# A change to a kernel

A Trainium2 kernel in raw Bass. Each change is traced through the code before it is run; then its result is given, and at the end why.

## The inputs

From the reference program:

~~~python
D_MODEL = 1024
BATCH = 1
SEQ = 256
DEPTH = 2
DEC_BATCH = 8
DEC_SEQ = 4
PAST_LEN = 2048
PAGE_SIZE = 128
GLA_HEADS = 4
GLA_DK = 64
GLA_DV = 128
GLA_RANK = 16
GLA_TAU = 16.0
GLA_CHUNK = 64
GMLP_GROUPS = 4
GMLP_WIDTH = 512
GMLP_CHUNK = 128
CONV_WIDTH = 512
CONV_K = 31
SWA_HEADS = 8
SWA_KV_HEADS = 2
SWA_GROUP = SWA_HEADS // SWA_KV_HEADS
SWA_HEAD_DIM = 64
WINDOW = 128
ROPE_DIM = SWA_HEAD_DIM // 4
ROPE_THETA = 500000.0
N_BRANCH = 4
BRANCH_WIDTH = 512
FFN_HIDDEN = ((8 * D_MODEL // 3 + 255) // 256) * 256
IN_SPLITS = (GLA_HEADS * GLA_DK, GLA_HEADS * GLA_DK, GLA_HEADS * GLA_DV, GLA_HEADS * GLA_DV, GLA_RANK,
             GMLP_WIDTH, GMLP_WIDTH, CONV_WIDTH, CONV_WIDTH,
             SWA_HEADS * SWA_HEAD_DIM, SWA_KV_HEADS * SWA_HEAD_DIM, SWA_KV_HEADS * SWA_HEAD_DIM)
IN_COLS = sum(IN_SPLITS)
NORM_EPS = 1e-6
LN_EPS = 1e-5
kernel_name = "hybrid_gla_gmlp_conv_swa_step"
~~~

The reference program's inputs, by name, type and shape:

~~~text
x_prompt: float32 [1, 256, 1024]
x_sample: float32 [8, 4, 1024]
state_gla: float32 [2, 8, 4, 64, 128]
state_conv: float32 [2, 8, 30, 512]
cache_swa_k: float32 [2, 8, 128, 2, 64]
cache_swa_v: float32 [2, 8, 128, 2, 64]
norm1_g: float32 [2, 1024]
w_in: float32 [2, 1024, 4368]
b_in: float32 [2, 4368]
w_alpha2: float32 [2, 16, 256]
b_alpha: float32 [2, 256]
gla_norm_g: float32 [2, 128]
gmlp_ln_g: float32 [2, 512]
gmlp_ln_b: float32 [2, 512]
w_spatial: float32 [2, 4, 128, 128]
b_spatial: float32 [2, 4, 128]
conv_w: float32 [2, 31, 512]
conv_b: float32 [2, 512]
conv_ln_g: float32 [2, 512]
conv_ln_b: float32 [2, 512]
q_norm_g: float32 [2, 64]
k_norm_g: float32 [2, 64]
sinks: float32 [2, 8]
w_gate: float32 [2, 1024, 4096]
b_gate: float32 [2, 4096]
w_branch: float32 [2, 4, 512, 1024]
w_out: float32 [2, 1024, 1024]
norm2_g: float32 [2, 1024]
w_gate_up: float32 [2, 1024, 5632]
w_down: float32 [2, 2816, 1024]
~~~

## The kernel

This version passes the check below. Parts that the changes do not touch are left out, as marked.

~~~python
import math
from contextlib import ExitStack
import concourse.bass as bass
import numpy as np
from concourse import mybir
DEPTH, D_MODEL, SEQ, DEC_B, DEC_T, PAST = 2, 1024, 256, 8, 4, 2048
WIN, HD, CONV_K, CONV_W = 128, 64, 31, 512
FFN = 2816
IN_COLS = 4368
P = 128
TS = DEC_B * DEC_T
T = SEQ + TS
KC = D_MODEL // P
HC = FFN // P
NSEG = SEQ // 64
HIST = CONV_K - 1
EXT = DEC_T + HIST
NEG = -1.0e30
C_A, C_G, D_Q, D_K, D_V, A_Q, A_K, A_V, A_R, B_U, B_V = 0, 4, 8, 12, 13, 14, 16, 18, 22, 26, 30
NZ = 34
RING = 4
UNIT = P
SLOT = KC * UNIT
DOWN_UNITS = (6, 8, 8)
# ... lines 25 to 30 left out
BLOCKS = DN0 + 3 * KC
TZ, TG = 0, NZ
TB = TG + 4 * KC
TO = TB + 4 * KC
TU = TO + KC
TD = TU + 2 * HC
TILES = TD + KC
C_TILES = 8
LO_ON_VECTOR = ((0, 1, 2, 3, 4, 5, 10), (0, 1, 2, 10))
LO_SWITCH = BR0 + RING
def lo_on_vector(g):
    l, b = divmod(g, BLOCKS)
    return b >= LO_SWITCH or b in LO_ON_VECTOR[l]
LO_AT = []
for _g in range(DEPTH * BLOCKS):
    LO_AT.append(1 + sum(1 for _h in range(_g) if lo_on_vector(_h) == lo_on_vector(_g)))
PER_BANK = [TB // 2 + (TILES - TB) // 4] * 2 + [(TILES - TB) // 4] * 2
assert TB % 2 == 0 and (TILES - TB) % 4 == 0 and (TU - TB) % 4 == 0
_cols, PARAM_AT = 0, {}
for _name, _n in (("b_in", NZ), ("b_gate", 4 * KC), ("norm1", KC), ("norm2", KC), ("b_alpha", 2), ("gla_g", 1),
                  ("gmlp_g", 4), ("gmlp_b", 4), ("conv_w", 4 * CONV_K), ("conv_b", 4), ("conv_g", 4),
                  ("conv_lb", 4), ("q_g", 1), ("k_g", 1), ("sink", 18), ("b_lr", 1)):
    PARAM_AT[_name] = _cols
    _cols += _n
PARAMS = _cols
CONST_AT, _cols = {}, 0
for _name, _n in (("ones", P), ("eps6", 1), ("eps5", 1), ("heads", TS), ("of_head", P), ("ident", P), ("upper", P), ("band", 2 * P),
                  ("new", 2 * (P + TS)), ("seg", T), ("cos", T), ("sin", T),
                  ("gla", 64), ("gla_s", TS), ("of_b", 4 * DEC_B), ("of_4", 2), ("rep", TS), ("spread", P)):
    CONST_AT[_name] = _cols
    _cols += _n
CONSTS = _cols
STEP = dict(
    chunk1=44, chunk2=45, chunk3=46, gla_spread=53, n1_sums=0, n1_rstd=0, n1_sums0=3, n1_rstd0=3, c_gate0=12,
    lr_sums=8, c_gate=8, qk_sq=14, qk_sums=14, qk_rstd=3, qk_turned=15, scores0=25, tok_copied=27, scores1=9,
    exp0=20, exp1=25, probs_turned=21, probs_copied=31, prompt_pv=26, prompt_od=25, smp_scores=27, conv0=35,
    conv1=48, exp_s=33, probs_s_turned=35, probs_s_copied=32, smp_pv=26, smp_od=36, decay_in=24, decay_log=22,
    v_copied=40, decay_exp=35, att_in=41, k_copied=43, gelu=46, chunks=43, smp_old=33, old_out=44, smp_out=47,
    gla_o=37, cv_mean=49, cv_sq=50, smp_update0=57, smp_update1=58, gla_sums=52, gla_rstd=52, cv_var=39, r_silu=54,
    c_silu=56, a_parts=51, gates0=60, gm_mean=60, gm_sq=61, gm_var=63, gv_done=64, gv_turned=65, gv_copied=68,
    mixed=68, gates1=62, gates2=63, gates3=72, gm_add=1, gm_centre=6, gm_add2=0, gm_scale=2, w_bd=3, b_out=68,
    in1=66, in2=66, in3=73, v_turn=3, k_turn=42, probs1_turned=0)
CONV_RUNS = (8, 1, 0, 2, 5, 2, 0, 2, 4, 1, 12, 3, 4, 3, 1, 4, 6, 5, 2, 4, 9, 10, 8, 9, 10, 7, 3, 8, 2, 0, 3, 5,
             2, 0, 5, 1, 0, 11, 2, 4, 2, 3, 6, 5, 0, 6, 7, 4, 13, 0, 11, 13, 7, 3)
STORES_PER_LAYER = 9
ORDER = (0, 3, 2, 1)
FIRST = SLOT // 2
UNSCALED = 5
X_SPLIT = KC - 1
FIRST_CONSTS = CONST_AT["heads"]
WARM_UP = 27
CONSTS_AT = 6
GLA_BANKS = (2, 3, 6, 7)
TURN = [(p + 8) % 16 if p < 16 else p for p in range(32)]
BRANCH_IN = ((A_R, "a_out"), (D_Q, "prompt_od"), (C_A, "c_out"), (B_U, "b_out"))
SPLIT_STEPS = {"in1": 1, "in2": 2, "in3": 3}
def bank_of(t):
    return t % 2 if t < TB else (t - TB) % 4
def turn_of(t):
    return t // 2 if t < TB else (t - TB) // 4 + (TB // 2 if bank_of(t) < 2 else 0)
def trunk_program(nc, dram):
    f32, f32r = mybir.dt.float32, mybir.dt.float32r
    ACT, ALU, AX = mybir.ActivationFunctionType, mybir.AluOpType, mybir.AxisListType
    ctx = ExitStack()
    with ctx:
        def sb(name, cols, dt=f32):
            return ctx.enter_context(nc.sbuf_tensor(name, [P, *cols], dt))
        def sem(name):
            return ctx.enter_context(nc.semaphore(name))
        over_at = -(-nc.sbuf_base // 32) * 32
        sb("over", [(NZ + 4 * KC) * T + 8])
        zg = nc.alloc_sbuf_tensor_at("zg", [P, NZ + 4 * KC, T], f32, offset=over_at)
        h_hi = nc.alloc_sbuf_tensor_at("h_hi", [P, HC, T], f32r, offset=over_at)
        h_lo = nc.alloc_sbuf_tensor_at("h_lo", [P, HC, T], f32r, offset=over_at + 4 * HC * T)
        zg_r = nc.alloc_sbuf_tensor_at("zg_r", [P, NZ + 4 * KC, T], f32r, offset=over_at)
        a_hi, a_lo = zg_r[:, C_G:C_G + 4, :], zg_r[:, A_V:A_V + 4, :]
        warm_up = zg_r[:, NZ + 4 * KC - 1, :]
        m_hi, m_lo = zg_r[:, 2 * HC:2 * HC + KC, :], zg_r[:, 2 * HC + KC:2 * HC + 2 * KC, :]
        raw = sb("raw", [RING, SLOT])
        w_hi, w_lo = sb("w_hi", [RING, SLOT], f32r), sb("w_lo", [RING, SLOT], f32r)
        x = sb("x", [KC, T])
        x_hi, x_lo = sb("x_hi", [KC, T], f32r), sb("x_lo", [KC, T], f32r)
        z, gate = zg[:, 0:NZ, :], zg[:, NZ:NZ + 4 * KC, :]
        work = sb("work", [6144])
        kv = sb("kv", [2048])
        prm = sb("prm", [PARAMS])
        cst = sb("cst", [CONSTS])
        w_lr = sb("w_lr", [KC, 32])
        w_a2 = sb("w_a2", [2 * P])
        w_sp = sb("w_sp", [4, P])
        b_sp = sb("b_sp", [4, P])
        w_bd = sb("w_bd", [4 * TS])
        hist_p = sb("hist_p", [4, SEQ + HIST])
        hist_s = sb("hist_s", [4, DEC_B, EXT])
        qz = sb("qz", [4, T])
        attz = sb("attz", [4, 2, P])
        vt = sb("vt", [2, P])
        vs = sb("vs", [2, P])
        small = sb("small", [5, 18])
        rs = sb("rs", [T])
        lr = sb("lr", [T])
        rs_m = sb("rs_m", [T])
        q_smp = sb("q_smp", [DEC_B, TS])
        state = sb("state", [2, P])
        ps = ctx.enter_context(nc.psum_tensor("ps", [P, 8, 512], f32))
        def p(name, i=0, n=1):
            at = PARAM_AT[name] + i
            return prm[:, at:at + n]
        def c(name, n=None, i=0):
            at = CONST_AT[name] + i
            return cst[:, at:at + (n or P)]
        added = work[:, 5760:5760 + T]
        sq = work[:, 0:KC * T].rearrange("p (c t) -> p c t", t=T)
        sq5 = work[:, 0:5 * T].rearrange("p (c t) -> p c t", t=T)
        r5 = work[:, 5 * T:10 * T].rearrange("p (c t) -> p c t", t=T)
        prob = work[:, 0:3072]
        prob_t = work[:, 3072:6144]
        prob0 = prob[:, 0:1024].rearrange("p (h k) -> p h k", k=P)
        prob1 = prob[:, 1024:3072].rearrange("p (h k) -> p h k", k=2 * P)
        prob0_t = prob_t[:, 0:1024]
        prob1_t = prob_t[:, 1024:3072].rearrange("p (a n) -> p a n", a=2)
        c_free = zg[:, C_G:C_G + 4, :].rearrange("p a t -> p (a t)")
# ... lines 153 to 177 left out
        def taps_of(k):
            a = hist_s[:, k, :, 0:DEC_T]
            return bass.AP(tensor=a.tensor, offset=a.offset, ap=[*a.ap, [1, CONV_K]])
# ... lines 181 to 190 left out
        squares = sem("squares")
# ... lines 192 to 200 left out
        zeroed = sem("zeroed")
        stored, cached, y_out = sem("stored"), sem("cached"), sem("y_out")
        ev = {}
        def E(name):
            if name not in ev:
                ev[name] = sem(name)
            return ev[name]
        def steps_of(place):
            def at(step):
                while place[0] < STEP[step]:
                    yield
            return at
        def branch_part(k):
            if k < 4:
                return a_hi[:, k, :], a_lo[:, k, :]
            return x_hi[:, k_slot(KC + k), :], x_lo[:, k_slot(KC + k), :]
        block = ctx.enter_context(nc.Block())
        def slot_free(eng, g):
            if g >= RING:
                eng.wait_ge(blocks_done, g - RING + 1)
        def wait_block(eng, l, b):
            eng.wait_ge(blocks_done, l * BLOCKS + b + 1)
        def wait_lo(eng, g):
            eng.wait_ge(lo_dve if lo_on_vector(g) else lo_pool, LO_AT[g])
        def wait_drained(eng, l, t):
            eng.wait_ge(bank_free[bank_of(t)], l * PER_BANK[bank_of(t)] + turn_of(t) + 1)
        def bank_wait(eng, l, t):
            before = l * PER_BANK[bank_of(t)] + turn_of(t)
            if before:
                eng.wait_ge(bank_free[bank_of(t)], before)
        XN, BR, MG, N2, NX = 0, KC, 3 * KC, 4 * KC, 5 * KC
        def x_part_at(l, k):
            return X_SPLIT + l * (6 * KC) + (k + 1)
        def x_piece(i):
            return dram["x"].rearrange("p (h c t) -> p h c t", h=4, t=T)[:, i]
        @block.sync
        def _(sp):
            def row(name, i):
                return dram[name][i:i + 1].rearrange("a p n -> (a p) n")
            def load(src, g, units):
                slot = g % RING
                if g >= RING:
                    wait_lo(sp, g - RING)
                sp.dma_start(raw[:, slot, 0:units * UNIT], src).then_inc(raw_in[slot], 16)
            def params(l):
                sp.dma_start(prm[:, :], row("params", l)).then_inc(prm_in, 16)
            def params0(at, to):
                sp.dma_start(prm[:, at:to], row("params", 0)[:, at:to])\
                    .then_inc(raw0_in if at == norm1 else prm_in, 16)
# ... lines 250 to 326 left out
        def _(pe):
            place = [0]
            at = steps_of(place)
            def hi_mm(out, slot, u, rh, rl, start):
                wh = w_hi[:, slot, u * UNIT:(u + 1) * UNIT]
                pe.matmul(out, wh, rh, start=start, stop=False)
                pe.matmul(out, wh, rl, start=False, stop=False)
            def lo_mm(out, slot, u, rh, stop):
                return pe.matmul(out, w_lo[:, slot, u * UNIT:(u + 1) * UNIT], rh, start=False, stop=stop)
            def split_mm(out, slot, u, rh, rl, start, stop):
                hi_mm(out, slot, u, rh, rl, start)
                return lo_mm(out, slot, u, rh, stop)
            def four_rows(bank, i, src):
                for j in range(4):
                    mm = pe.matmul(ps[TS * j:TS * j + TS, bank, i * P:(i + 1) * P], src, c("ident"), start=True, stop=True)
                return mm
            def sum_of(bank, src, event):
                pe.matmul(ps[:, bank, 0:T], c("ones"), src, start=True, stop=True).then_inc(E(event), 1)
            def mixers(l, l1):
                yield from at("n1_sums" if l else "n1_sums0")
                if l == 0:
                    pe.wait_ge(E("eps_in"), 16)
                    pe.wait_ge(E("x_squared"), 1)
                else:
                    pe.wait_ge(squares, 2 * l * (KC - 1))
                sum_of(7, sq[:, 0, :], "n1_sums")
                yield from at("lr_sums")
                pe.wait_ge(E("w_lr_ready"), l1)
                pe.wait_ge(const_in, 16)
                pe.wait_ge(E("x_scaled"), l1)
                for k in range(KC):
                    part = slice(32 * (k % 4), 32 * (k % 4) + 32)
                    mm = pe.matmul(ps[part, 6, 0:T], w_lr[:, k, :], sq[:, k, :], start=k < 4, stop=k >= 4)
                mm.then_inc(E("lr_sums"), 1)
                yield from at("qk_sums")
                pe.wait_ge(E("qk_sq"), l1)
                pe.wait_ge(E("lr_ready"), l1)
                for k in range(5):
                    r = slice(TS * (k % 4), TS * (k % 4) + TS)
                    mm = pe.matmul(ps[r, 2 + k // 4, 0:T], c("heads", TS), sq5[:, k, :], start=True, stop=True)
                mm.then_inc(E("qk_sums"), 1)
                yield from at("qk_turned")
# ... lines 369 to 377 left out
                pe.transpose(ps[0:TS, 6, 2 * P:3 * P], z[:, D_V, SEQ:T], c("ident"))
                pe.transpose(ps[0:TS, 6, 3 * P:4 * P], z[:, D_K, SEQ:T], c("ident")).then_inc(E("tok_turned"), 1)
                for j in range(4):
                    for kvh in range(2):
# ... lines 382 to 511 left out
                def updates(a):
                    for k in range(2):
                        for odd in range(2):
                            rows = slice(64 * odd, 64 * odd + 64)
                            for par in range(2):
                                o, at_h = slice(64 * par, 64 * par + 64), k * P + 64 * par
                                h = 2 * k + par
                                mm = pe.matmul(ps[o, 4 + odd, k * P:(k + 1) * P], k_tok[rows, a, at_h:at_h + 64],
                                               v_tok[rows, a, h * P:(h + 1) * P], start=True, stop=True)
                    mm.then_inc(E("update"), 1)
                def from_state(ch):
                    pe.wait_ge(E("state_step"), l * NSEG + ch)
                    out = ps[:, 2 + ch // 2, :].rearrange("p (h i) -> p h i", h=4)
                    for k in range(2):
                        mm = pe.matmul(out[:, 2 * k:2 * k + 2, 64 * (ch % 2):64 * (ch % 2) + 64], state[:, k, :],
                                       qz[:, 2 * k:2 * k + 2, ch * 64:ch * 64 + 64], start=False, stop=True,
                                       skip_group_check=True)
                    mm.then_inc(E("chunk_out"), 1)
# ... lines 530 to 549 left out
                pe.wait_ge(E("old_out"), l1)
                pe.matmul(ps[:, 6, 0:P], v_heads, att_s.rearrange("p h i -> p (h i)"), start=True, stop=False, skip_group_check=True)
                of_rows = c("ident").rearrange("p (j r) -> p j r", j=4)[:, :, 0:16].rearrange("p j (h t) -> p j h t", h=4)
                out = ps[:, 6, 0:P].rearrange("p (h b t) -> p b h t", h=4, b=DEC_B)
                for half in range(2):
                    mm = pe.matmul(out[:, 4 * half:4 * half + 4], old_out[:, half * P:(half + 1) * P], of_rows, start=False,
                                   stop=True, skip_group_check=True)
                mm.then_inc(E("smp_out"), 1)
                yield from at("cv_mean")
                pe.wait_ge(E("cv_added"), l1)
                sum_of(7, added, "cv_mean")
                yield from at("gla_sums")
                pe.wait_ge(E("gla_sq"), l1)
                pe.wait_ge(E("cv_centred"), l1)
                for h in range(4):
                    mm = pe.matmul(ps[TS * h:TS * h + TS, 2, 0:T], c("ones", TS), z[:, A_V + h, :], start=True, stop=True)
                mm.then_inc(E("gla_sums"), 1)
                yield from at("cv_var")
                pe.wait_ge(E("cv_sq_added"), l1)
                sum_of(5, added, "cv_var")
                yield from at("gla_spread")
                pe.wait_ge(E("gla_rstd"), l1)
                for h in range(4):
                    r = slice(TS * h, TS * h + TS)
                    mm = pe.matmul(ps[:, GLA_BANKS[h], 0:T], c("spread")[r], gla_rs[r], start=True, stop=True)
                mm.then_inc(E("gla_spread"), 1)
                yield from at("smp_update0")
                pe.wait_ge(E("k_own_done"), l1)
                pe.wait_ge(E("state_done"), l1)
                pe.wait_ge(E("gla_normed"), l1)
                pe.wait_ge(E("cv_rstd"), l1)
                for i in range(2):
                    for k in range(2):
                        for j in range(4):
                            r = slice(TS * j, TS * j + TS)
                            for par in range(2):
                                o, at_h = slice(64 * par, 64 * par + 64), k * P + 64 * par
                                h = 2 * k + par
                                col = (2 * i + k) * P
                                mm = pe.matmul(ps[o, 2 + j, col:col + P], k_own[r, i, at_h:at_h + 64],
                                               v_tok_s[r, h * P:(h + 1) * P], start=True, stop=True)
                mm.then_inc(E("smp_update"), 1)
                yield from at("gm_mean")
                pe.wait_ge(E("smp_added"), l1)
                pe.wait_ge(E("gm_added"), l1)
                sum_of(4, added, "gm_mean")
                yield from at("gm_var")
                pe.wait_ge(E("gm_sq_added"), l1)
                sum_of(5, added, "gm_var")
                yield from at("gv_turned")
                for g in range(4):
                    pe.wait_ge(E("gv_done"), 4 * l + g + 1)
                    for a in range(2):
                        pe.transpose(ps[:, 4 + a, g * P:(g + 1) * P], z[:, B_V + g, a * P:(a + 1) * P], c("ident"))
                for g in range(4):
                    mm = pe.matmul(ps[TS * g:TS * g + TS, 6, 0:P], z[:, B_V + g, SEQ:T], c("ident"), start=True, stop=True)
                mm.then_inc(E("gv_turned"), 1)
                pe.wait_ge(E("w_sp_masked"), l1)
                for g in range(4):
                    mm = pe.matmul(ps[TS * g:TS * g + TS, 7, 0:DEC_T], c("rep", TS)[0:P], w_sp[:, g, 0:DEC_T],
                                   start=True, stop=True)
                mm.then_inc(E("corner"), 1)
                yield from at("mixed")
                pe.wait_ge(E("gv_copied"), l1)
                pe.wait_ge(E("w_bd_done"), l1)
                for g in range(4):
                    for a in range(2):
                        pe.matmul(ps[:, 4 + a, g * P:(g + 1) * P], gv_tok[:, a, g * P:(g + 1) * P], w_sp[:, g, :],
                                  start=True, stop=True)
                pe.matmul(ps[:, 7, 0:P], gv_tok_s, w_bd[:, :], start=True, stop=True).then_inc(E("mixed"), 1)
            pe.wait_ge(zeroed, 1)
            for _ in range(WARM_UP):
                pe.matmul(ps[:, 7, 0:T], warm_up[:, 0:P], warm_up, start=True, stop=True)
            for l in range(DEPTH):
# ... lines 624 to 626 left out
                def z_part(t, u):
                    return split_mm(ps[:, t % 2, 0:T], (g0 + t) % RING, u, x_hi[:, u, :], x_lo[:, u, :], u == 0, u == KC - 1)
# ... lines 629 to 683 left out
                def out_part(t, u):
                    if t == 0:
                        pe.wait_ge(xl_done, x_part_at(l, MG + u))
                    return split_mm(ps[:, t % 4, 0:T], (g0 + O0 + t) % RING, u, m_hi[:, u, :], m_lo[:, u, :], u == 0, u == KC - 1)
# ... lines 688 to 714 left out
                for t, parts in [(0, range(late)), (1, range(late)), (0, range(late, KC)), (1, range(late, KC))] \
                        + [(t, range(KC)) for t in range(2, 2 * HC)]:
                    if parts[0] == 0:
                        wait_lo(pe, g0 + U0 + t)
                        bank_wait(pe, l, TU + t)
                    for u in parts:
                        if t == 0:
                            pe.wait_ge(xl_done, x_part_at(l, N2 + u))
                        mm = split_mm(ps[:, t % 4, 0:T], (g0 + U0 + t) % RING, u, x_hi[:, u, :], x_lo[:, u, :], u == 0, u == KC - 1)
                    if parts[-1] == KC - 1:
                        mm.then_inc(blocks_done, 1)
                    if t == 1 and parts[-1] == KC - 1:
                        pe.wait_ge(squares, (2 * l + 1) * (KC - 1))
                        sum_of(7, sq[:, 0, :], "n2_sums")
                for t in range(KC):
                    done = 0
                    for q, n in enumerate(DOWN_UNITS):
                        g = g0 + DN0 + 3 * t + q
                        wait_lo(pe, g)
                        if q == 0:
                            bank_wait(pe, l, TD + t)
                        for u in range(n):
                            if t == 0:
# ... lines 738 to 743 left out
        def _(act):
            place = [0]
            at = steps_of(place)
            chain = [0]
            def link(ins, l):
                ins.then_inc(act_link, 1)
                chain[0] += 1
                act.wait_ge(act_link, chain[0])
            def split(g):
                slot = g % RING
                if g < DEPTH * BLOCKS:
                    act.wait_ge(raw_in[slot], 16 * (g // RING + 1))
                    slot_free(act, g)
                    act.activation(w_hi[:, slot, :], raw[:, slot, :], ACT.Copy).then_inc(hi_done, 1)
            def drain_z(l, t):
                wait_block(act, l, Z0 + t)
                ins = act.activation(z[:, t, :], ps[:, t % 2, 0:T], ACT.Identity, bias=p("b_in", t))
                ins.then_inc(bank_free[t % 2], 1)
            def drain_gate(l, t):
                wait_block(act, l, G0 + t)
                act.activation(gate[:, t, :], ps[:, t % 2, 0:T], ACT.Identity, bias=p("b_gate", t)).then_inc(bank_free[t % 2], 1)
            def logs():
                act.preload_act_table_set("natural_log_exp_and_others")
            def rstd(l, out, sums, n, eps, event):
                for o, v in zip(out, sums):
                    ins = act.activation(o, v, ACT.Ln, scale=1.0 / n, bias=c(eps, 1)[0:o.shape[0]])
                link(ins, l)
                for o in out:
                    ins = act.activation(o, o, ACT.Exp, scale=-0.5)
                ins.then_inc(E(event), 1)
            def gates(l, i):
                for t in (i * KC + KC - 2, i * KC + KC - 1):
                    wait_drained(act, l, TG + t)
                v = gate[:, i * KC:(i + 1) * KC, :]
                act.activation(v, v, ACT.Sigmoid).then_inc(E("gates_done"), 1)
            def conv_out(l, half):
                act.wait_ge(E("conv_sums"), 2 * l + half + 1)
                if half == 0:
                    act.wait_ge(E("conv_samples"), l + 1)
                    for k in range(4):
                        act.activation(z[:, C_A + k, SEQ:T], z[:, C_A + k, SEQ:T], ACT.Identity, bias=p("conv_b", k))
                for i in range(2):
                    k = 2 * half + i
                    ins = act.activation(z[:, C_A + k, 0:SEQ], ps[:, 7, i * SEQ:(i + 1) * SEQ], ACT.Identity, bias=p("conv_b", k))
                ins.then_inc(E("conv_out"), 1)
            def mixers(l, l1):
                yield from at("n1_rstd" if l else "n1_rstd0")
                act.wait_ge(E("eps_in"), 16)
                act.wait_ge(prm_in, (l1 + 1) * 16)
                act.wait_ge(E("n1_sums"), l1)
                logs()
                rstd(l, [rs[:, :]], [ps[:, 7, 0:T]], D_MODEL, "eps6", "n1_rstd")
# ... lines 796 to 909 left out
                act.wait_ge(E("gla_sums"), l1)
                act.wait_ge(E("cv_var"), l1)
                act.activation(gla_rs, ps[:, 2, 0:T], ACT.Ln, scale=1.0 / P, bias=c("eps6", 1))
                link(act.activation(rs_m[:, :], ps[:, 5, 0:T], ACT.Ln, scale=1.0 / 512, bias=c("eps5", 1)), l)
# ... lines 914 to 935 left out
                logs()
                act.wait_ge(E("gm_var"), l1)
                rstd(l, [rs_m[:, :]], [ps[:, 5, 0:T]], 512, "eps5", "gm_rstd")
                for k in range(4):
# ... lines 940 to 950 left out
            def merged_part(l, k):
                act.wait_ge(summed, l * (3 * KC) + (2 * KC + k + 1))
                act.activation(m_hi[:, k, :], gate[:, k, :], ACT.Copy).then_inc(xh_done, 1)
            def branch_input(l, k, src):
                act.activation(branch_part(k)[0], src, ACT.Copy).then_inc(xh_done, 1)
            def normed_part(which, k):
                act.activation(x_hi[:, k, :], x[:, k, :], ACT.Copy, scale=p(f"norm{which}", k)).then_inc(xh_done, 1)
            def xn_part(l, k):
                if k < KC - 1:
                    act.wait_ge(xh_free, l * (KC - 1) + k + 1)
                else:
                    wait_block(act, l, C_TILES - 1)
                act.activation(x_hi[:, k, :], sq[:, k, :], ACT.Copy, scale=p("norm1", k)).then_inc(xh_done, 1)
            def square(k):
                act.activation(sq[:, k, :], x[:, k, :], ACT.Square).then_inc(sq_done, 1)
            for i in range(3):
                act.dma_start(x[:, 2 * i:2 * i + 2, :], x_piece(i)).then_inc(x_in[i], 16)
# ... lines 968 to 984 left out
            act.activation(z[:, 0, :], ps[:, 0, 0:T], ACT.Copy).then_inc(bank_free[0], 1)
            act.activation(sq, x[:, :, :], ACT.Square).then_inc(E("x_sq"), 1)
            for l in range(DEPTH):
                l1 = l + 1
                g0 = l * BLOCKS
                mix = mixers(l, l1)
                for t in range(NZ):
# ... lines 992 to 996 left out
                    if l == 0 and t == CONSTS_AT:
                        act.dma_start(cst[:, FIRST_CONSTS:CONSTS], dram["consts"][:, FIRST_CONSTS:CONSTS]).then_inc(const_in, 16)
                    split(g0 + t + 3)
                    if t == C_TILES - 1:
# ... lines 1001 to 1014 left out
                for b in range(2 * KC):
                    split(g0 + BR0 + b + 3)
                    for step, i in SPLIT_STEPS.items():
                        if STEP[step] != BR0 + b:
                            continue
                        tile, event = BRANCH_IN[i]
                        act.wait_ge(E(event), l1)
                        if i == 3:
                            wait_block(act, l, BR0 + 7)
# ... lines 1024 to 1044 left out
                logs()
                act.wait_ge(E("n2_sums"), l1)
                rstd(l, [rs[:, :]], [ps[:, 7, 0:T]], D_MODEL, "eps6", "n2_rstd")
                act.wait_ge(stored, l1 * (16 * STORES_PER_LAYER))
# ... lines 1049 to 1073 left out
        def _(dve):
            chain = [0]
            place = [0]
            at = steps_of(place)
            def link(ins, l):
                ins.then_inc(dve_link, 1)
                chain[0] += 1
                dve.wait_ge(dve_link, chain[0])
            def split(g):
                if g < DEPTH * BLOCKS and lo_on_vector(g):
                    slot = g % RING
                    dve.wait_ge(hi_done, g + 1)
                    dve.tensor_tensor(w_lo[:, slot, :], raw[:, slot, :], w_hi[:, slot, :].bitcast(f32), ALU.subtract)\
                        .then_inc(lo_dve, 1)
            def merged_part(l, k):
                dve.wait_ge(xh_done, x_part_at(l, MG + k))
                dve.tensor_tensor(m_lo[:, k, :], gate[:, k, :], m_hi[:, k, :].bitcast(f32), ALU.subtract).then_inc(xl_done, 1)
            def branch_input(l, k, src):
                hi, lo = branch_part(k)
                dve.wait_ge(xh_done, x_part_at(l, BR + k))
                dve.tensor_tensor(lo, src, hi.bitcast(f32), ALU.subtract).then_inc(xl_done, 1)
            def normed_part(count, which, k):
                dve.wait_ge(xh_done, count)
                dve.scalar_tensor_tensor(out=x_lo[:, k, :], in0=x[:, k, :], scalar=p(f"norm{which}", k),
                                         in1=x_hi[:, k, :].bitcast(f32), op0=ALU.mult, op1=ALU.subtract).then_inc(xl_done, 1)
            def drain_c(l, t):
                if l == 0 and t < UNSCALED:
                    wait_drained(dve, l, TZ + t)
                    dve.tensor_tensor(z[:, t, :], z[:, t, :], rs[:, :], ALU.mult).then_inc(E("c_scaled"), 1)
                    dve.wait_ge(E("c_scaled"), t + 1)
                else:
                    wait_block(dve, l, Z0 + t)
                    dve.tensor_tensor(z[:, t, :], ps[:, t % 2, 0:T], rs[:, :], ALU.mult).then_inc(bank_free[t % 2], 1)
            def bcast(ap, n):
                return ap.unsqueeze(1).to_broadcast([P, n, ap.shape[1]])
            def conv(l, l1):
# ... lines 1110 to 1138 left out
                for half in range(2):
# ... lines 1140 to 1143 left out
                    for tap in range(CONV_K):
                        for i in range(2):
# ... lines 1146 to 1149 left out
                            if tap:
                                dve.wait_ge(dve_link, before[i])
                                ins = dve.scalar_tensor_tensor(out=acc, in0=src, scalar=w, in1=acc, op0=ALU.mult, op1=ALU.add)
                            else:
                                ins = dve.tensor_scalar(acc, src, w, None, ALU.mult)
                            if tap == CONV_K - 1 and i:
                                ins.then_inc(E("conv_sums"), 1)
                            else:
                                ins.then_inc(dve_link, 1)
                                chain[0] += 1
                                before[i] = chain[0]
                        yield
            def add_chunks(src, event):
                dve.tensor_reduce(added, src.rearrange("p c t -> p t c"), AX.X, ALU.add).then_inc(E(event), 1)
            def layer_norm(l, l1, tile, mean_bank, squared, name):
                t4 = z[:, tile:tile + 4, :]
                add_chunks(t4, f"{name}_added")
                yield
                dve.wait_ge(E(f"{name}_mean"), l1)
                dve.scalar_tensor_tensor(out=t4, in0=bcast(ps[:, mean_bank, 0:T], 4), scalar=-1.0 / 512, in1=t4,
                                         op0=ALU.mult, op1=ALU.add).then_inc(E(f"{name}_centred"), 1)
                yield
                dve.wait_ge(E(f"{name}_sq"), l1)
                add_chunks(squared, f"{name}_sq_added")
                yield
                dve.wait_ge(E(f"{name}_rstd"), l1)
                if name == "cv":
                    dve.tensor_tensor(t4, t4, bcast(rs_m[:, :], 4), ALU.mult).then_inc(E("cv_scaled"), 1)
                else:
                    for k in range(4):
                        dve.tensor_tensor(z[:, tile + k, :], z[:, tile + k, :], rs_m[:, :], ALU.mult).then_inc(E("gm_scaled"), 1)
            def softmax_in(l, l1, cols, event):
                link(dve.tensor_tensor(small[:, 0, cols], small[:, 0, cols], p("sink", 0, 18)[:, cols], ALU.max), l)
                dve.tensor_scalar(small[:, 1, cols], small[:, 0, cols], -1.0, None, ALU.mult)
                dve.tensor_tensor(small[:, 2, cols], p("sink", 0, 18)[:, cols], small[:, 0, cols], ALU.subtract)\
                    .then_inc(E(event), 1)
            def softmax_out(l, l1, cols, probs, event):
                link(dve.tensor_tensor(small[:, 3, cols], small[:, 3, cols], small[:, 2, cols], ALU.add), l)
                link(dve.reciprocal(small[:, 4, cols], small[:, 3, cols]), l)
                n, m = probs.shape[1], probs.shape[2]
                dve.tensor_tensor(probs, probs, small[:, 4, cols].unsqueeze(2).to_broadcast([P, n, m]), ALU.mult)\
                    .then_inc(E(event), 1)
            def mixers(l, l1, conv_steps):
                dve.wait_ge(const_in, 16)
# ... lines 1194 to 1203 left out
                link(dve.tensor_tensor(z[:, D_Q:D_Q + 5, :], z[:, D_Q:D_Q + 5, :], bcast(c("cos", T), 5), ALU.mult), l)
                dve.tensor_tensor(z[:, D_Q:D_Q + 5, :], z[:, D_Q:D_Q + 5, :], r5, ALU.add).then_inc(E("qk_done"), 1)
                yield
                dve.wait_ge(E("scores0"), l1)
# ... lines 1208 to 1335 left out
                new = s_smp[:, :, :, :].rearrange("p (i j) a v -> p i j (a v)", i=2)
                dve.tensor_tensor(new, new, ps[:, 2:6, :].rearrange("p j (i n) -> p i j n", i=2), ALU.add).then_inc(E("smp_added"), 1)
                yield
                yield
                dve.wait_ge(E("smp_added"), l1)
                dve.nop().then_inc(E("state_s_done"), 1)
            def gmlp(l, l1):
# ... lines 1343 to 1361 left out
                for a in range(2):
                    ins = dve.tensor_tensor(g_tmp[:, :, a * P:(a + 1) * P], ps[:, 4 + a, :].rearrange("p (g t) -> p g t", g=4), b_sp[:, :, :], ALU.add)
                for g in range(4):
                    ins = dve.tensor_tensor(g_tmp[:, g, SEQ:T].rearrange("p (b t) -> p b t", t=DEC_T),
                                            ps[:, 7, g * TS:g * TS + TS].rearrange("p (b t) -> p b t", t=DEC_T),
                                            bcast(b_sp[:, g, 0:DEC_T], DEC_B), ALU.add)
                link(ins, l)
                dve.wait_ge(E("u_gelu"), l1)
                dve.tensor_tensor(z[:, B_U:B_U + 4, :], z[:, B_U:B_U + 4, :], g_tmp, ALU.mult).then_inc(E("b_out"), 1)
            dve.memset(warm_up.bitcast(f32), 0.0).then_inc(zeroed, 1)
            dve.memset(hist_p[:, :, 0:HIST], 0.0).then_inc(zeroed, 1)
            dve.memset(qz[:, :, :], 0.0)
            dve.memset(q_smp[:, :, :], 0.0)
            dve.memset(attz[:, :, :, :], 0.0).then_inc(zeroed, 1)
            dve.wait_ge(zeroed, 3)
            def split_half(slot, i, count, signal):
                cols = slice(i * FIRST, i * FIRST + FIRST)
                dve.wait_ge(hi_done if i else hi_half, count)
                dve.tensor_tensor(w_lo[:, slot, cols], raw[:, slot, cols], w_hi[:, slot, cols].bitcast(f32), ALU.subtract)\
                    .then_inc(signal, 1)
            split_half(0, 0, 1, lo_half)
            for k in range(X_SPLIT):
                if k == 4:
                    split_half(1, 0, 2, lo_half)
                    split_half(0, 1, 1, lo_dve)
                normed_part(k + 1, 1, k)
            split_half(1, 1, 2, lo_dve)
            split(2)
            dve.wait_ge(E("x_sq"), 1)
            for n in (4, 2, 1):
                ins = dve.tensor_tensor(sq[:, 0:n, :], sq[:, 0:n, :], sq[:, n:2 * n, :], ALU.add)
                if n > 1:
                    link(ins, 0)
                if n == 4:
                    split(3)
            ins.then_inc(E("x_squared"), 1)
            split(4)
            split(5)
            for l in range(DEPTH):
                l1 = l + 1
                g0 = l * BLOCKS
                dve.wait_ge(E("n1_rstd"), l1)
                order = (0, 1, 2, 3, 4, 5, 6) if l else (5, 6)
                for i, t in enumerate(order):
                    if i == (2 if l else 0):
                        dve.tensor_tensor(sq, x[:, :, :], bcast(rs[:, :], KC), ALU.mult).then_inc(E("x_scaled"), 1)
                    drain_c(l, t)
                    if i == (4 if l else 0):
                        dve.wait_ge(w_lr_in, l1 * 16)
                        dve.tensor_tensor(w_lr[:, :, :], w_lr[:, :, :], p("norm1", 0, KC).unsqueeze(2).to_broadcast([P, KC, 32]), ALU.mult)\
                            .then_inc(E("w_lr_ready"), 1)
                if l:
                    split(g0 + 10)
                for k in range(KC):
                    dve.wait_ge(xh_done, x_part_at(l, XN + k))
                    dve.scalar_tensor_tensor(out=x_lo[:, k, :], in0=sq[:, k, :], scalar=p("norm1", k),
                                             in1=x_hi[:, k, :].bitcast(f32), op0=ALU.mult, op1=ALU.subtract).then_inc(xl_done, 1)
                drain_c(l, C_TILES - 1)
                if l == 0:
# ... lines 1421 to 1423 left out
                dve.wait_ge(E("lr_sums"), l1)
                dve.tensor_scalar(lr[:, :], ps[:, 6, 0:T], p("b_lr"), None, ALU.add).then_inc(E("lr_ready"), 1)
                conv_steps = conv(l, l1)
                mix = mixers(l, l1, conv_steps)
# ... lines 1428 to 1437 left out
                for b in range(2 * KC):
# ... lines 1439 to 1447 left out
                    for step, i in SPLIT_STEPS.items():
                        if STEP[step] != BR0 + b:
                            continue
                        tile, event = BRANCH_IN[i]
                        dve.wait_ge(E(event), l1)
                        for k in range(4):
                            branch_input(l, 4 * i + k, z[:, tile + k, :])
# ... lines 1455 to 1462 left out
                for t in range(KC):
                    wait_block(dve, l, O0 + t)
                    dve.tensor_tensor(x[:, t, :], ps[:, t % 4, 0:T], x[:, t, :], ALU.add).then_inc(bank_free[t % 4], 1)
                    if t:
                        normed_part(x_part_at(l, N2 + t - 1), 2, t - 1)
                    if t < KC - 1:
                        split(g0 + O0 + t + 3)
                normed_part(x_part_at(l, N2 + KC - 1), 2, KC - 1)
                split(g0 + U0 + 2)
                split(g0 + U0 + 3)
                dve.wait_ge(stored, l1 * (16 * STORES_PER_LAYER))
                dve.wait_ge(cached, l1 * 32)
                dve.wait_ge(xl_done, x_part_at(l, N2 + KC - 1))
                dve.nop().then_inc(E("layer_free"), 1)
                dve.wait_ge(E("n2_rstd"), l1)
                for t in range(2 * HC):
                    k = t // 2
                    wait_block(dve, l, U0 + t)
                    if t % 2 == 0:
                        dve.tensor_tensor(gate_s[:, k % 2, :], ps[:, t % 4, 0:T], rs[:, :], ALU.mult).then_inc(bank_free[t % 4], 1)
# ... lines 1483 to 1491 left out
                for t in range(KC):
                    for b in range(DN0 + 3 * t + 3, DN0 + 3 * t + 6):
                        split(g0 + b)
                    wait_block(dve, l, DN0 + 3 * t + 2)
                    dve.tensor_tensor(x[:, t, :], ps[:, t % 4, 0:T], x[:, t, :], ALU.add).then_inc(bank_free[t % 4], 1)
                    if t and l + 1 < DEPTH:
                        normed_part(x_part_at(l, NX + t - 1), 1, t - 1)
# ... lines 1499 to 1501 left out
        def _(pool):
            def add_squares(n):
                for k in range(1, KC):
                    pool.wait_ge(sq_done, n * KC + (k + 1))
                    if k >= 2:
                        pool.wait_ge(squares, n * (KC - 1) + (k - 1))
                    pool.tensor_tensor(sq[:, 0, :], sq[:, 0, :], sq[:, k, :], ALU.add).then_inc(squares, 1)
            pool.wait_ge(raw0_in, 32)
            pool.wait_ge(x_in[3], 16)
            for i in range(KC - X_SPLIT):
                k = X_SPLIT + i
                pool.tensor_scalar(sq[:, k, :], x[:, k, :], p("norm1", k), None, ALU.mult).then_inc(E("x_pool"), 1)
                pool.wait_ge(E("x_pool"), 3 * i + 1)
                pool.tensor_copy(x_hi[:, k, :], sq[:, k, :]).then_inc(E("x_pool"), 1)
                pool.wait_ge(E("x_pool"), 3 * i + 2)
                pool.tensor_tensor(x_lo[:, k, :], sq[:, k, :], x_hi[:, k, :].bitcast(f32), ALU.subtract).then_inc(E("x_pool"), 1)
            def lo_part(g):
                slot = g % RING
                pool.wait_ge(hi_done, g + 1)
                pool.tensor_tensor(w_lo[:, slot, :], raw[:, slot, :], w_hi[:, slot, :].bitcast(f32), ALU.subtract).then_inc(lo_pool, 1)
            for l in range(DEPTH):
                l1 = l + 1
# ... lines 1524 to 1529 left out
                        pool.tensor_tensor(w_sp[:, :, :], w_sp[:, :, :], c("upper").unsqueeze(1).to_broadcast([P, 4, P]),
                                           ALU.mult).then_inc(E("w_sp_masked"), 1)
                for i in range(1, 4):
                    for d in range(KC):
                        t = i * KC + d
                        wait_drained(pool, l, TB + t)
                        if i >= 2:
                            pool.wait_ge(summed, l * (3 * KC) + (i - 2) * KC + d + 1)
                        pool.tensor_tensor(gate[:, d, :], gate[:, d, :], gate[:, t, :], ALU.add).then_inc(summed, 1)
                add_squares(2 * l)
                for k in range(HC):
# ... lines 1541 to 1544 left out
def k_slot(k):
    if KC <= k < 3 * KC:
        i, u = (k - KC) // 4, (k - KC) % 4
        return 4 * (i % 2) + u
    return k % KC
def constants():
    t = np.zeros((P, CONSTS), np.float32)
    def put(name, a):
        t[0:a.shape[0], CONST_AT[name]:CONST_AT[name] + a.shape[1]] = a
    i = np.arange(P)
    put("ones", np.ones((P, P)))
    put("heads", i[:, None] // HD == np.arange(TS)[None, :] // 16)
    put("of_head", (i[:, None] % TS % 16 == 0) & (i[:, None] % TS // 16 == i[None, :] // HD))
    half, rope = HD // 8, HD // 4
    put("ident", np.eye(P))
    put("upper", i[:, None] <= i[None, :])
    d = i[:, None] - (np.arange(2 * P)[None, :] - P)
    put("band", np.where((d >= 0) & (d < WIN), 0.0, NEG))
    row_t = i % DEC_T
    s, b = np.arange(TS), np.arange(DEC_B)
    own = 4 * np.arange(2)[None, :, None] + (i // TS)[:, None, None]
    old = np.broadcast_to(i[None, None, :] > row_t[:, None, None], (P, 2, P))
    new = (s[None, None, :] // DEC_T == own) & (s[None, None, :] % DEC_T <= row_t[:, None, None])
    put("new", np.where(np.concatenate([old, new], 2), 0.0, NEG).reshape(P, -1))
    put("eps6", np.full((P, 1), 1e-6))
    put("eps5", np.full((P, 1), 1e-5))
# ... lines 1571 to 1583 left out
    put("gla_s", np.tile((s[:, None] // DEC_T == s[None, :] // DEC_T) & (s[:, None] <= s[None, :]), (4, 1)))
# ... lines 1585 to 1591 left out
def kernel(**inputs):
# ... lines 1593 to 1595 left out
    L = DEPTH
    def per_feature(v):
        return v.reshape(L, -1, P).transpose(0, 2, 1)
    def blocks(w):
        k, n = w.shape[1] // P, w.shape[2] // P
        return np.ascontiguousarray(w.reshape(L, k, P, n, P).transpose(0, 3, 2, 1, 4)).reshape(L * n, P, k * P)
    heads = np.arange(8).reshape(2, 4).T.reshape(-1)
# ... lines 1603 to 1615 left out
    sink_s = np.broadcast_to(np.tile(np.repeat(sink, DEC_T, 1), (1, 4))[:, :, None], (L, P, 2))
# ... lines 1617 to 1659 left out
    for name, v in arrays.items():
        dram[name] = nc.dram_tensor(f"in_{name}", v.shape, mybir.dt.from_np(v.dtype), kind="ExternalInput").ap()
    for name, shape in outs.items():
        dram[name] = nc.dram_tensor(f"out_{name}", shape, mybir.dt.float32, kind="ExternalOutput").ap()
# ... lines 1664 to 1676 left out
    return tuple(np.ascontiguousarray(o) for o in out)
~~~

## The check

Each version is built for the chip and then run in the instruction-level simulator with its race detector on. The run must end, and the outputs must be finite and agree with the reference within bounds. A version can fail by a data race, a semaphore race, a deadlock, NaN or inf, wrong values, a read of memory that it has not written, or a refusal by the build. The simulator fills memory that was never written with NaN and refuses most reads of bytes that still belong to an earlier tile. The race detector takes semaphore waits and drains, with what follows from them, as order. Queue order serves between TensorE's matmuls and transposes, except in the row-tile case below; on another engine it does not order a compute instruction's write after an earlier compute instruction's read, whatever the distance. It also counts as data races, when nothing orders them, two engines on one PSUM bank and 32-partition quadrant, reads included; two matmuls from different row tiles of one tiling mode into one bank and quadrant; and two Pool instructions in which different Q7 cores both read or both write the same 16 partitions, the cores being counted from each operand's start partition. A wait on an engine's compute instruction covers its earlier compute instructions. Most reads of SBUF or PSUM bytes last written under another tensor's name are refused, padding included.

## Change 1, to the kernel above

~~~diff
--- before.py
+++ after.py
@@ -111,10 +111,14 @@
         x = sb("x", [KC, T])
         x_hi, x_lo = sb("x_hi", [KC, T], f32r), sb("x_lo", [KC, T], f32r)
         z, gate = zg[:, 0:NZ, :], zg[:, NZ:NZ + 4 * KC, :]
+        work_at = -(-nc.sbuf_base // 32) * 32
         work = sb("work", [6144])
         kv = sb("kv", [2048])
         prm = sb("prm", [PARAMS])
+        cst_at = -(-nc.sbuf_base // 32) * 32
         cst = sb("cst", [CONSTS])
+        cst_r = nc.alloc_sbuf_tensor_at("cst_r", [P, CONSTS], f32r, offset=cst_at)
+        work_r = nc.alloc_sbuf_tensor_at("work_r", [P, 6144], f32r, offset=work_at)
         w_lr = sb("w_lr", [KC, 32])
         w_a2 = sb("w_a2", [2 * P])
         w_sp = sb("w_sp", [4, P])
@@ -140,6 +144,8 @@
             at = CONST_AT[name] + i
             return cst[:, at:at + (n or P)]
         added = work[:, 5760:5760 + T]
+        part_hi, part_lo = work_r[:, 5760 - 2 * T:5760 - T], work_r[:, 5760 - T:5760]
+        ones_r = cst_r[:, CONST_AT["ones"]:CONST_AT["ones"] + P]
         sq = work[:, 0:KC * T].rearrange("p (c t) -> p c t", t=T)
         sq5 = work[:, 0:5 * T].rearrange("p (c t) -> p c t", t=T)
         r5 = work[:, 5 * T:10 * T].rearrange("p (c t) -> p c t", t=T)
@@ -340,16 +346,15 @@
                 for j in range(4):
                     mm = pe.matmul(ps[TS * j:TS * j + TS, bank, i * P:(i + 1) * P], src, c("ident"), start=True, stop=True)
                 return mm
-            def sum_of(bank, src, event):
-                pe.matmul(ps[:, bank, 0:T], c("ones"), src, start=True, stop=True).then_inc(E(event), 1)
+            def sum_of_parts(bank, event):
+                pe.matmul(ps[:, bank, 0:T], ones_r, part_hi, start=True, stop=False)
+                pe.matmul(ps[:, bank, 0:T], ones_r, part_lo, start=False, stop=True).then_inc(E(event), 1)
             def mixers(l, l1):
                 yield from at("n1_sums" if l else "n1_sums0")
                 if l == 0:
                     pe.wait_ge(E("eps_in"), 16)
-                    pe.wait_ge(E("x_squared"), 1)
-                else:
-                    pe.wait_ge(squares, 2 * l * (KC - 1))
-                sum_of(7, sq[:, 0, :], "n1_sums")
+                pe.wait_ge(E("x_squared"), 2 * l + 1)
+                sum_of_parts(7, "n1_sums")
                 yield from at("lr_sums")
                 pe.wait_ge(E("w_lr_ready"), l1)
                 pe.wait_ge(const_in, 16)
@@ -557,7 +562,7 @@
                 mm.then_inc(E("smp_out"), 1)
                 yield from at("cv_mean")
                 pe.wait_ge(E("cv_added"), l1)
-                sum_of(7, added, "cv_mean")
+                sum_of_parts(7, "cv_mean")
                 yield from at("gla_sums")
                 pe.wait_ge(E("gla_sq"), l1)
                 pe.wait_ge(E("cv_centred"), l1)
@@ -566,7 +571,7 @@
                 mm.then_inc(E("gla_sums"), 1)
                 yield from at("cv_var")
                 pe.wait_ge(E("cv_sq_added"), l1)
-                sum_of(5, added, "cv_var")
+                sum_of_parts(5, "cv_var")
                 yield from at("gla_spread")
                 pe.wait_ge(E("gla_rstd"), l1)
                 for h in range(4):
@@ -592,10 +597,10 @@
                 yield from at("gm_mean")
                 pe.wait_ge(E("smp_added"), l1)
                 pe.wait_ge(E("gm_added"), l1)
-                sum_of(4, added, "gm_mean")
+                sum_of_parts(4, "gm_mean")
                 yield from at("gm_var")
                 pe.wait_ge(E("gm_sq_added"), l1)
-                sum_of(5, added, "gm_var")
+                sum_of_parts(5, "gm_var")
                 yield from at("gv_turned")
                 for g in range(4):
                     pe.wait_ge(E("gv_done"), 4 * l + g + 1)
@@ -724,8 +729,8 @@
                     if parts[-1] == KC - 1:
                         mm.then_inc(blocks_done, 1)
                     if t == 1 and parts[-1] == KC - 1:
-                        pe.wait_ge(squares, (2 * l + 1) * (KC - 1))
-                        sum_of(7, sq[:, 0, :], "n2_sums")
+                        pe.wait_ge(E("x_squared"), 2 * l + 2)
+                        sum_of_parts(7, "n2_sums")
                 for t in range(KC):
                     done = 0
                     for q, n in enumerate(DOWN_UNITS):
@@ -1096,6 +1101,9 @@
                 dve.wait_ge(xh_done, count)
                 dve.scalar_tensor_tensor(out=x_lo[:, k, :], in0=x[:, k, :], scalar=p(f"norm{which}", k),
                                          in1=x_hi[:, k, :].bitcast(f32), op0=ALU.mult, op1=ALU.subtract).then_inc(xl_done, 1)
+            def parts_of(src, event):
+                link(dve.tensor_copy(part_hi, src), 0)
+                dve.tensor_tensor(part_lo, src, part_hi.bitcast(f32), ALU.subtract).then_inc(E(event), 1)
             def drain_c(l, t):
                 if l == 0 and t < UNSCALED:
                     wait_drained(dve, l, TZ + t)
@@ -1160,7 +1168,8 @@
                                 before[i] = chain[0]
                         yield
             def add_chunks(src, event):
-                dve.tensor_reduce(added, src.rearrange("p c t -> p t c"), AX.X, ALU.add).then_inc(E(event), 1)
+                link(dve.tensor_reduce(added, src.rearrange("p c t -> p t c"), AX.X, ALU.add), 0)
+                parts_of(added, event)
             def layer_norm(l, l1, tile, mean_bank, squared, name):
                 t4 = z[:, tile:tile + 4, :]
                 add_chunks(t4, f"{name}_added")
@@ -1390,16 +1399,18 @@
             dve.wait_ge(E("x_sq"), 1)
             for n in (4, 2, 1):
                 ins = dve.tensor_tensor(sq[:, 0:n, :], sq[:, 0:n, :], sq[:, n:2 * n, :], ALU.add)
-                if n > 1:
-                    link(ins, 0)
+                link(ins, 0)
                 if n == 4:
                     split(3)
-            ins.then_inc(E("x_squared"), 1)
+            parts_of(sq[:, 0, :], "x_squared")
             split(4)
             split(5)
             for l in range(DEPTH):
                 l1 = l + 1
                 g0 = l * BLOCKS
+                if l:
+                    dve.wait_ge(squares, 2 * l * (KC - 1))
+                    parts_of(sq[:, 0, :], "x_squared")
                 dve.wait_ge(E("n1_rstd"), l1)
                 order = (0, 1, 2, 3, 4, 5, 6) if l else (5, 6)
                 for i, t in enumerate(order):
@@ -1470,6 +1481,8 @@
                 normed_part(x_part_at(l, N2 + KC - 1), 2, KC - 1)
                 split(g0 + U0 + 2)
                 split(g0 + U0 + 3)
+                dve.wait_ge(squares, (2 * l + 1) * (KC - 1))
+                parts_of(sq[:, 0, :], "x_squared")
                 dve.wait_ge(stored, l1 * (16 * STORES_PER_LAYER))
                 dve.wait_ge(cached, l1 * 32)
                 dve.wait_ge(xl_done, x_part_at(l, N2 + KC - 1))
~~~

### Trace

**Step 1. Hunks in order.**
- Allocation: records `work_at` and `cst_at`, adds `cst_r` [P, CONSTS] and `work_r` [P, 6144], both f32r, placed over `cst` and `work`.
- Views: `part_hi` = work_r columns 5184:5472, `part_lo` = work_r columns 5472:5760 (T = 288), `ones_r` = cst_r columns 0:128.
- PE: `sum_of` becomes `sum_of_parts`, two f32r matmuls into one bank (7, 5 or 4).
- n1 sums: waits `x_squared` >= 2l+1 in both layers. The `squares` wait leaves PE.
- cv_mean (bank 7), cv_var (5), gm_mean (4), gm_var (5) switch helper.
- n2 sums: waits `x_squared` >= 2l+2, bank 7.
- DVE: adds `parts_of`; `add_chunks` now links the reduce and calls it.
- DVE prologue: all three adds linked, then `parts_of(sq[:, 0, :], "x_squared")`.
- DVE layer head for l = 1, and after `split(g0 + U0 + 3)`: waits `squares`, then calls `parts_of`.

**Step 2. Do the aliases land where intended?** `work_at` is `sbuf_base` rounded up to 32, and `work` is the next allocation. Likewise for `cst`. PARAMS adds up as 34+32+8+8+2+1+4+4+124+4+4+4+1+1+18+1 = 250 columns, 1000 bytes, which is 8 over a multiple of 32. Whether `sb("cst")` starts at the rounded base depends on the allocator's alignment. The old code pads `over` by 8 floats, which leaves that unclear. The address is at least a multiple of 4, so element alignment for a 4-byte dtype holds either way. The aliases add no space, since they lie over existing tensors. This step leaves the exact overlay open, and the verdict should not need it.

**Step 3. Are the new operands legal?** `dve.tensor_copy(part_hi, src)` goes f32 to f32r within SBUF, as the split of x on Pool does. `part_hi.bitcast(f32)` as a subtract input has the same form as `w_hi[...].bitcast(f32)`. Both SBUF inputs start at partition 0, so they share a quadrant. In the matmul both operands are f32r, the output is [128, 288] fp32, 1152 bytes, inside one 2 KiB bank. The first has `start=True, stop=False`, the second `start=False, stop=True`: one proper accumulation group with no matmul in between. Would the build object to f32r data not produced as f32r? `dve.memset(warm_up.bitcast(f32), 0.0)` feeds f32r matmuls in the passing version through an f32 write, so such a producer is not refused there. A DMA producer under another tensor is not tested by that line; the Trainium skill does not say.

**Step 4. Semaphore counts for `x_squared`.** Increments come from DVE alone, one per `parts_of`: prologue 1, layer 0 after U0+3 gives 2, layer 1 head gives 3, layer 1 after U0+3 gives 4. PE waits: n1 l=0 wants 1, n2 l=0 wants 2, n1 l=1 wants 3, n2 l=1 wants 4. Every wait matches one increment by one engine in order, so the counts close.

**Step 5. Does the moved `squares` wait make a cycle?** Layer 0: DVE waits `squares` >= 7, from `add_squares(0)`, which needs `sq_done` from ACT's `square(k)`. The exact place of `square` is in left-out ACT lines; it needs x[:, k], which DVE has written in its O0 loop before this wait. ACT needs to feed `hi_done` for U0+3 first, which requires that slot's load (`raw_in`) and block U0-1. PE needs `x_squared` 2 only after tile t == 1 of U0. Nothing printed needs DVE work after the new wait. At the layer 1 head, DVE waits `squares` >= 14, produced by Pool after the last x tiles, which DVE wrote at the end of layer 0. No cycle shows in printed lines.

**Step 6. Read after write on DVE.** `parts_of` reads `sq[:, 0, :]`. In the prologue n == 1 is now linked, so `dve_link` is waited before the copy. In `add_chunks` the reduce is linked before `parts_of(added, event)`. Inside `parts_of` the copy is linked before the subtract reads `part_hi`. The increment sits on the subtract, the later of the two instructions, and a wait on it covers the copy. PE therefore sees both halves.

**Step 7. Can `part_hi` be overwritten while PE reads it?** cv_sq parts come after DVE waits `cv_mean`; gm_sq parts come after `gm_mean`; gm_added parts come after the cv chain, where DVE waits `cv_rstd`, which follows `cv_var`. The layer 1 head follows layer 0's `n2_rstd` wait, and that follows `n2_sums`. n2 parts follow the gm chain. The earlier reads are ordered. Another user of columns 5184:5760 is `prob_t` (3072:6144), and unseen views in mixers and gmlp may be others; those lines are left out, so overlap with live data there cannot be judged.

**Step 8. Who writes part bytes under `work_r`?** `part_hi` and `part_lo` are written through `work_r` and read through `work_r` by DVE and PE. First use: prologue copy and subtract, then `sum_of_parts(7, "n1_sums")`. These bytes carry the right name at the first read, and full widths of 288 columns are written. This operand closes.

**Step 9. Who writes `ones_r` bytes under `cst_r`?** `ones_r = cst_r[:, 0:128]` is a read-only view. A printed constants load is `act.dma_start(cst[:, FIRST_CONSTS:CONSTS], ...)`, under the name `cst`, and it begins at `heads`, column 130. Columns 0:130 (ones, eps6, eps5) are loaded elsewhere, signalled by `eps_in`; that load is in left-out lines. Could it write `cst_r`? The name `cst_r` is created by this diff, and no hunk changes a load or adds a write into it. The unseen load is unchanged code that predates the name. So no instruction in the program writes under `cst_r`. The bytes hold data written as `cst`, or, if step 2's rounding shifts the overlay, some bytes under another neighbour's name or unwritten. In both cases the read is not of `cst_r` data.

The existing aliases keep this rule: `warm_up` is written through `zg_r` with a bitcast to f32 and then read through `zg_r`. `c("ones")` was a view of `cst` and hence read under its writer's name.

**Step 10. When is it met?** PE runs the warm-up, then enters the layer 0 mixer at `n1_sums0`, place 3. It waits `eps_in` >= 16 and `x_squared` >= 1, then issues `pe.matmul(ps[:, 7, 0:T], ones_r, part_hi, ...)`. The check refuses most reads of bytes last written under another tensor's name. This occurs on every schedule, before cv or gm sums.

**Step 11. Weighing.** The counts, links and group flags hold. The overlap of the part columns with hidden work views is open but would act later. A build refusal over the f32r source is possible but no printed line supports it. The forecast is a refused read at the first `sum_of_parts` of layer 0, through `ones_r`, whose bytes were never written as `cst_r`.

Verdict before the run: it reads memory that it has not written, or goes out of bounds (chance of passing: 4 in 100).

### Result

The version read memory that it had not written, or went out of bounds.

~~~text
RuntimeError: Attempt to read data for sbuf tensor cst_r_53 (id: 21) accessed memory that's potentially conflicting with
  - cst (line 97, 
~~~

## Why change 1 failed

Another version passed the same check. Against the failing version (the hunks that bear on the fault; 2 others are left out):

~~~diff
--- before.py
+++ after.py
@@ -115,9 +115,8 @@
         work = sb("work", [6144])
         kv = sb("kv", [2048])
         prm = sb("prm", [PARAMS])
-        cst_at = -(-nc.sbuf_base // 32) * 32
         cst = sb("cst", [CONSTS])
-        cst_r = nc.alloc_sbuf_tensor_at("cst_r", [P, CONSTS], f32r, offset=cst_at)
+        ones_r = sb("ones_r", [P], f32r)
         work_r = nc.alloc_sbuf_tensor_at("work_r", [P, 6144], f32r, offset=work_at)
         w_lr = sb("w_lr", [KC, 32])
         w_a2 = sb("w_a2", [2 * P])
@@ -145,7 +144,6 @@
             return cst[:, at:at + (n or P)]
         added = work[:, 5760:5760 + T]
         part_hi, part_lo = work_r[:, 5760 - 2 * T:5760 - T], work_r[:, 5760 - T:5760]
-        ones_r = cst_r[:, CONST_AT["ones"]:CONST_AT["ones"] + P]
         sq = work[:, 0:KC * T].rearrange("p (c t) -> p c t", t=T)
         sq5 = work[:, 0:5 * T].rearrange("p (c t) -> p c t", t=T)
         r5 = work[:, 5 * T:10 * T].rearrange("p (c t) -> p c t", t=T)
@@ -347,8 +345,8 @@
                     mm = pe.matmul(ps[TS * j:TS * j + TS, bank, i * P:(i + 1) * P], src, c("ident"), start=True, stop=True)
                 return mm
             def sum_of_parts(bank, event):
-                pe.matmul(ps[:, bank, 0:T], ones_r, part_hi, start=True, stop=False)
-                pe.matmul(ps[:, bank, 0:T], ones_r, part_lo, start=False, stop=True).then_inc(E(event), 1)
+                pe.matmul(ps[:, bank, 0:T], ones_r[:, :], part_hi, start=True, stop=False)
+                pe.matmul(ps[:, bank, 0:T], ones_r[:, :], part_lo, start=False, stop=True).then_inc(E(event), 1)
             def mixers(l, l1):
                 yield from at("n1_sums" if l else "n1_sums0")
                 if l == 0:
@@ -1380,9 +1378,10 @@
             dve.memset(warm_up.bitcast(f32), 0.0).then_inc(zeroed, 1)
             dve.memset(hist_p[:, :, 0:HIST], 0.0).then_inc(zeroed, 1)
             dve.memset(qz[:, :, :], 0.0)
+            dve.memset(ones_r[:, :].bitcast(f32), 1.0).then_inc(zeroed, 1)
             dve.memset(q_smp[:, :, :], 0.0)
             dve.memset(attz[:, :, :, :], 0.0).then_inc(zeroed, 1)
-            dve.wait_ge(zeroed, 3)
+            dve.wait_ge(zeroed, 4)
             def split_half(slot, i, count, signal):
                 cols = slice(i * FIRST, i * FIRST + FIRST)
                 dve.wait_ge(hi_done if i else hi_half, count)
~~~

The deciding rule is the check's own: most reads of bytes last written under another tensor's name are refused. Change 1 creates `cst_r` over `cst` with `alloc_sbuf_tensor_at`, and `ones_r` is a view of it. No printed line and no hunk writes through `cst_r`. The printed constants load targets `cst`; the load behind `eps_in`, which presumably brings columns 0 to 129, is left out. After `eps_in` and `x_squared`, PE issues `pe.matmul(ps[:, bank, 0:T], ones_r, part_hi, ...)`. The message names `cst_r_53` as the tensor read and `cst` as the conflict, but no instruction. That the layer 0 `n1_sums` matmul is the first offender is likely.

In the passing kernel the same ones were read through `c("ones")`, a view of `cst` itself.

The repair gives `ones_r` its own f32r allocation, drops the view, reads `ones_r[:, :]`, and fills it with `dve.memset(ones_r[:, :].bitcast(f32), 1.0)`. DVE waits `zeroed` >= 4 before its later work, so `x_squared` orders the memset before PE's read. This cures the fault, since the read has a writer under its own name.

Chip (not run): if `cst_at` equals the start of `cst`, the bytes are the right ones and only the checker objects. The rounding of `sbuf_base` against the real start is not shown, and a shifted view would give wrong sums, so this is unclear.

The trace in hindsight. The forecast was right. Step 9 decided it: no hunk writes into `cst_r`, while the loads write `cst`, and step 10 carried this to the first `sum_of_parts`. The recounts hold: PARAMS is 250 columns or 1000 bytes, `heads` begins at column 130, the part columns are 5184:5472 and 5472:5760, and `x_squared` reaches 1, 2, 3, 4. The result settles the ownership question of step 9. The message is a refused read in the run, not a build error, so the build took the f32r source of step 3; the passing version fills `ones_r` by memset and says nothing about a DMA producer. Its printed hunks keep `work_r` and the part views. Two hunks are left out, so that it also keeps `parts_of` and the moved `squares` waits, which would settle the doubts of steps 5 and 7 for the simulator, is likely but not shown. The exact overlay of `cst_r` in step 2 stays open. Steps 5, 7 and 9 rested partly on left-out lines: ACT's `square` calls, the mixers and the constants load.

To carry over. When a change reads existing bytes through a new alias of another dtype, find an instruction that writes those bytes under the alias's own name before the first read. In this checker a load under the old name does not count, even if the address and contents are the same.
